# A change to a kernel

A Trainium2 kernel in Tile for eight cores. Each change is traced through the code before it is run; then its result is given, and at the end why.

## The inputs

From the reference program:

~~~python
D_MODEL = 2048
BATCH = 1
SEQ = 256
DEPTH = 1
CHUNK = 64
EPS = 1e-6
PLE_DIM = 256
POOL_WINDOWS = (2, 4, 8, 16)
POOL_WIDTH = D_MODEL // 2
POOL_GROUP_DIM = POOL_WIDTH // len(POOL_WINDOWS)
SGU_BLOCK = 128
SGU_GROUPS = 8
SGU_WIDTH = D_MODEL // 2
SGU_GROUP_DIM = SGU_WIDTH // SGU_GROUPS
N_IN = POOL_WIDTH + 2 * SGU_WIDTH
N_EXPERT_GROUPS = 4
EXPERTS_PER_GROUP = 8
N_EXPERTS = N_EXPERT_GROUPS * EXPERTS_PER_GROUP
TOP_K_EXPERT = 2
D_EXPERT = D_MODEL // 4
MOE_BLOCK_ROWS = 256
kernel_name = "hybrid_pool_sgu_hmoe_block"
~~~

The reference program's inputs, by name, type and shape, before any split over the cores:

~~~text
x: bfloat16 [1, 256, 2048]
p: bfloat16 [1, 1, 256, 256]
g_mix: bfloat16 [1, 2048]
w_in: bfloat16 [1, 2048, 3072]
w_pool: bfloat16 [1, 4, 256, 256]
pool_scale: bfloat16 [1, 1024]
w_branch_a: bfloat16 [1, 1024, 2048]
sgu_ln_g: bfloat16 [1, 1024]
sgu_ln_b: bfloat16 [1, 1024]
w_spatial: bfloat16 [1, 8, 128, 128]
b_spatial: bfloat16 [1, 8, 128]
w_branch_b: bfloat16 [1, 1024, 2048]
w_merge_gate: bfloat16 [1, 2048, 4096]
b_merge_gate: bfloat16 [1, 4096]
w_out: bfloat16 [1, 2048, 2048]
g_ffn: bfloat16 [1, 2048]
w_router_group: bfloat16 [1, 2048, 4]
b_router_group: bfloat16 [1, 4]
w_router_expert: bfloat16 [1, 4, 2048, 8]
b_router_expert: bfloat16 [1, 4, 8]
w_exp_gate: bfloat16 [1, 32, 2048, 512]
w_exp_up: bfloat16 [1, 32, 2048, 512]
w_exp_down: bfloat16 [1, 32, 512, 2048]
g_ple: bfloat16 [1, 2048]
w_ple_gate: bfloat16 [1, 2048, 2048]
b_ple_gate: bfloat16 [1, 2048]
w_ple_up: bfloat16 [1, 256, 2048]
g_final: bfloat16 [2048]
~~~

## The kernel

This version passes the check below. Parts that the changes do not touch are left out, as marked.

~~~python
import numpy as np
import concourse.bass as bass
from concourse import mybir
from concourse.masks import make_identity
BF = mybir.dt.bfloat16
FH = mybir.dt.float16
F32 = mybir.dt.float32
U32 = mybir.dt.uint32
ACT = mybir.ActivationFunctionType
OP = mybir.AluOpType
AX = mybir.AxisListType
ALL = ("core_a", "core_b", "hbm")
GROUPS = [list(range(8))]
D = 2048
EPS = 1e-6
SQD = float(D) ** 0.5
CAP = 64
def input_shard_spec():
    return {
        "w_branch_a": (None, None, ALL),
        "w_branch_b": (None, None, ALL),
        "w_out": (None, None, ALL),
        "w_ple_gate": (None, None, ALL),
        "w_ple_up": (None, None, ALL),
        "b_ple_gate": (None, ALL),
        "g_ffn": (None, ALL),
        "g_ple": (None, ALL),
        "g_final": (ALL,),
        "sgu_ln_g": (None, ALL),
        "sgu_ln_b": (None, ALL),
        "w_spatial": (None, ALL, None, None),
        "b_spatial": (None, ALL, None),
        "w_router_group": (None, ALL, None),
        "w_router_expert": (None, None, ALL, None),
# ... lines 35 to 37 left out
    }
def _pool_tables():
    t = np.zeros((4, 256, 256), np.float32)
    for g, w in enumerate((2, 4, 8, 16)):
        for i in range(256):
            lo = max(0, i - w + 1)
            t[g, lo : i + 1, i] = 1.0 / min(i + 1, w)
            t[g, i, i] -= 1.0
    return t
def kernel(tc, ins, outs):
    nc = tc.nc
    out = outs[0]
    pid_s = nc.sync.partition_id()
    pool_tab = nc.inline_tensor(_pool_tables().reshape(4 * 256, 256).astype(np.float16), name="pool_tab")
    sel_np = np.broadcast_to(
        (np.arange(8)[:, None, None] * 4 + np.arange(4)[None, None, :]).astype(np.float32),
        (8, 128, 4),
    ).copy()
    sel_tab = nc.inline_tensor(sel_np.reshape(8 * 128, 4), name="sel_tab")
    with (
        tc.sbuf_pool(name="wp", bufs=1) as wp,
        tc.sbuf_pool(name="sb", bufs=1) as sb,
        tc.psum_pool(name="ps", bufs=8) as psp,
    ):
        def ps(name, dt=F32):
            return psp.tile([128, 512 if dt == F32 else 1024], dt, name=name, tag="ps")
        mhalf = sb.tile([128, 2], F32, name="mhalf")
        nc.vector.memset(mhalf[:], -0.5)
        def rsqrt(dst, src, eps):
            w = dst.shape[1]
            nc.vector.tensor_scalar(dst, src, eps, None, OP.add)
            nc.gpsimd.tensor_tensor(dst, dst, mhalf[:, 0:w], OP.pow)
        from concourse.mybir import DependencyClass, DependencyInfo, DependencyReason
        paced = []
        INFLIGHT = 3
        def load(dst, src, pace=True):
            d = nc.sync.dma_start(out=dst, in_=src)
            if pace:
                if len(paced) >= INFLIGHT:
                    tc.add_manual_dep(
                        d.ins,
                        paced[-INFLIGHT].ins.name,
                        DependencyInfo(DependencyClass.Sync, DependencyReason.DATA),
                        reason="bounded number of bulk loads in flight",
                    )
                paced.append(d)
            return d
        RING = 13
        def ring(name):
            return wp.tile([128, 16, 256], BF, name=name, tag="ring", bufs=RING)
        rows = lambda ap: ap.rearrange("(r p) -> r p", p=128)
        vec = sb.tile([40, 128], BF, name="vec")
        nc.vector.memset(vec[:], 0.0)
        nc.scalar.dma_start(out=vec[0:16, :], in_=rows(ins["g_mix"][0]))
        xt = sb.tile([128, 2, D], BF, name="xt", tag="act8", bufs=5)
        for i in range(2):
            load(xt[:, i, :], ins["x"][0, i * 128 : (i + 1) * 128, :])
        win = ins["w_in"][0].rearrange("(j p) n -> p j n", p=128)
        wva = ring("wva")
        wu_in = ring("wu_in")
        load(wva[:, :, 0:128], win[:, :, bass.ds(pid_s * 128 + 2048, 128)])
        load(wva[:, :, 128:256], win[:, :, bass.ds(pid_s * 128, 128)])
        load(wu_in[:, :, 0:128], win[:, :, bass.ds(pid_s * 128 + 1024, 128)])
        small = [
            (vec[16:17, :], rows(ins["sgu_ln_g"][0])),
            (vec[17:18, :], rows(ins["sgu_ln_b"][0])),
            (vec[34:35, :], ins["b_spatial"][0]),
        ]
        wsp = sb.tile([128, 128], BF, name="wsp")
        small.append((wsp[:], ins["w_spatial"][0, 0]))
        bt = sb.tile([128, 2, 256], FH, name="bt")
        small.append(
            (
                bt[:],
                pool_tab[:, :].rearrange("(g i p) n -> p g i n", g=4, p=128)[:, bass.ds(pid_s // 2, 1)].squeeze(1),
            )
        )
        small.append((vec[36:38, :], rows(ins["b_merge_gate"][0, bass.ds(pid_s * 256, 256)])))
        small.append((vec[38:40, :], rows(ins["b_merge_gate"][0, bass.ds(pid_s * 256 + 2048, 256)])))
        for a, b in small:
            load(a, b, pace=False)
        wmg_d = ins["w_merge_gate"][0].rearrange("(j p) n -> p j n", p=128)
        wmg = [ring("wmg0"), ring("wmg1")]
        for q in range(2):
            for hf in range(2):
                load(
                    wmg[q][:, hf * 8 : hf * 8 + 8, :],
                    wmg_d[:, hf * 8 : hf * 8 + 8, bass.ds(pid_s * 256 + 2048 * q, 256)],
                )
        xs = sb.tile([128, 2, 256], BF, name="xs")
        wr = sb.tile([128, 2, 36], BF, name="wr")
        pt = sb.tile([128, 2, 256], BF, name="pt", tag="t1", bufs=4)
        wpu = sb.tile([128, 2, 256], BF, name="wpu", tag="t1", bufs=4)
        perm4 = sb.tile([128, 4], F32, name="perm4")
        small = [
            (vec[18:26, :], rows(ins["pool_scale"][0])),
            (vec[26:28, :], rows(ins["g_ffn"][0])),
            (vec[28:30, :], rows(ins["g_ple"][0])),
            (vec[30:32, :], rows(ins["g_final"])),
            (vec[32:34, :], rows(ins["b_ple_gate"][0])),
            (vec[35:36, 0:4], ins["b_router_group"][:, :]),
            (vec[35:36, 4:36], ins["b_router_expert"][:, :, :].rearrange("a g e -> a (g e)")),
            (xs[:], ins["x"][0].rearrange("(i p) n -> p i n", p=128)[:, :, bass.ds(pid_s * 256, 256)]),
            (wr[:, :, 0:4], ins["w_router_group"][0].rearrange("(m p) g -> p m g", p=128)),
        ]
        for m in range(2):
            small.append(
                (
                    wr[:, m, 4:36].rearrange("p (g e) -> p g e", g=4),
                    ins["w_router_expert"][0, :, m * 128 : (m + 1) * 128, :].rearrange("g p e -> p g e"),
                )
            )
        small += [
            (pt[:], ins["p"][0, 0].rearrange("(i p) n -> p i n", p=128)),
            (wpu[:], ins["w_ple_up"][0].rearrange("(k p) n -> p k n", p=128)),
            (perm4[:], sel_tab[:, :].rearrange("(c p) n -> p c n", p=128)[:, bass.ds(pid_s, 1)].squeeze(1)),
        ]
        for a, b in small:
            load(a, b, pace=False)
        wpl = sb.tile([128, 8, 256], BF, name="wpl")
        load(wpl[:], ins["w_pool"][0].rearrange("g (i p) n -> p (g i) n", p=128))
        wab = ring("wab")
        wba, wbb = wab[:, 0:8, :], wab[:, 8:16, :]
        load(wba, ins["w_branch_a"][0].rearrange("(k p) n -> p k n", p=128))
        load(wbb, ins["w_branch_b"][0].rearrange("(k p) n -> p k n", p=128))
        wo = ring("wo")
        for hf in range(2):
            load(
                wo[:, hf * 8 : hf * 8 + 8, :],
                ins["w_out"][0].rearrange("(k p) n -> p k n", p=128)[:, hf * 8 : hf * 8 + 8, :],
            )
        wgd, wud, wdd = ins["w_exp_gate"][0], ins["w_exp_up"][0], ins["w_exp_down"][0]
        gu = [[[None] * 2 for _ in range(2)] for _ in range(4)]
        for q in range(2):
            for kh in range(2):
                for w, src in ((0, wgd), (1, wud)):
                    for e in (2 * q, 2 * q + 1):
                        t = ring(f"gu{e}{w}{kh}")[:].rearrange("p a b -> p (a b)").rearrange("p (k n) -> p k n", n=512)
                        for hf in range(2):
                            r0 = kh * 1024 + hf * 512
                            load(
                                t[:, hf * 4 : hf * 4 + 4, :],
                                src[e, r0 : r0 + 512].rearrange("(j p) n -> p j n", p=128),
                            )
                        gu[e][w][kh] = t
        wdn = []
        for n in range(4):
            pair = []
            for q in range(2):
                t = ring(f"d{n}{q}")[:].rearrange("p a b -> p (a b)").rearrange("p (h k n) -> p h k n", h=2, n=512)
                for hh in range(2):
                    load(
                        t[:, hh],
                        wdd[2 * q + hh].rearrange("(j p) n -> p j n", p=128)[:, :, n * 512 : (n + 1) * 512],
                    )
                pair.append(t)
            wdn.append(pair)
        wpg = ring("wpg")
        for hf in range(2):
            load(
                wpg[:, hf * 8 : hf * 8 + 8, :],
                ins["w_ple_gate"][0].rearrange("(k p) n -> p k n", p=128)[:, hf * 8 : hf * 8 + 8, :],
            )
        identf = sb.tile([128, 128], F32, name="identf")
        make_identity(nc, identf[:])
        ident = sb.tile([128, 128], BF, name="ident")
        nc.vector.tensor_copy(ident[:], identf[:])
        ones = sb.tile([128, 128], BF, name="ones")
        nc.vector.memset(ones[:], 1.0)
        onesf = sb.tile([128, 128], F32, name="onesf")
        nc.vector.memset(onesf[:], 1.0)
        ustr = sb.tile([128, 128], BF, name="ustr")
        nc.gpsimd.affine_select(
            out=ustr[:], in_=ones[:], compare_op=OP.is_gt, fill=0.0, base=0, pattern=[[1, 128]], channel_multiplier=-1
        )
        io64i = sb.tile([128, CAP], mybir.dt.int32, name="io64i")
        nc.gpsimd.iota(io64i[:], pattern=[[1, CAP]], base=0, channel_multiplier=0)
        io64 = sb.tile([128, CAP], F32, name="io64")
        nc.vector.tensor_copy(io64[:], io64i[:])
        iogi = sb.tile([128, 4, 8], mybir.dt.int32, name="iogi")
        nc.gpsimd.iota(iogi[:], pattern=[[1, 4], [0, 8]], base=0, channel_multiplier=0)
        iog = sb.tile([128, 32], F32, name="iog")
        nc.vector.tensor_copy(iog[:], iogi[:].rearrange("p a b -> p (a b)"))
        pgm = ps("pgm", BF)
        nc.tensor.transpose(pgm[:, 0:16], vec[0:16, :], ident[0:16, 0:16])
        gmixT = sb.tile([128, 16], F32, name="gmixT")
        nc.vector.tensor_scalar(gmixT[:], pgm[:, 0:16], SQD, None, OP.mult)
        hT = sb.tile([128, 16, 256], FH, name="hT", tag="act8", bufs=5)
        for jj in range(4):
# ... lines 227 to 233 left out
            for j4 in range(4):
                j = jj * 4 + j4
                if j4 % 2:
                    nc.scalar.activation(
                        hT[:, j, :], pT[:, j4 * 256 : j4 * 256 + 256], ACT.Copy, scale=gmixT[:, j : j + 1]
                    )
                else:
                    nc.vector.tensor_scalar(
                        hT[:, j, :], pT[:, j4 * 256 : j4 * 256 + 256], gmixT[:, j : j + 1], None, OP.mult
                    )
        ssx = sb.tile([128, 2], F32, name="ssx")
        junk = sb.tile([128, 2, D], BF, name="junk", tag="act8", bufs=5)
        nc.scalar.activation(junk[:, 0, :], xt[:, 0, :], ACT.Square, accum_out=ssx[:, 0:1])
        nc.vector.scalar_tensor_tensor(
            junk[:, 1, :], xt[:, 1, :], 1.0, xt[:, 1, :], OP.mult, OP.mult, accum_out=ssx[:, 1:2]
        )
        rsx = sb.tile([128, 2], F32, name="rsx")
        rsqrt(rsx[:], ssx[:], D * EPS)
        prx = ps("prx")
        dg = sb.tile([128, 2, 128], F32, name="dg", tag="j1", bufs=2)
        for i in range(2):
            nc.vector.tensor_scalar(dg[:, i, :], identf[:], rsx[:, i : i + 1], None, OP.mult)
            nc.tensor.matmul(prx[:, i * 128 : (i + 1) * 128], lhsT=onesf[:], rhs=dg[:, i, :], start=True, stop=True)
        rxb = sb.tile([128, 256], F32, name="rxb")
        nc.vector.tensor_copy(rxb[:], prx[:, 0:256])
        pvec = ps("pvec", BF)
        nc.tensor.transpose(pvec[:, 0:40], vec[:], ident[0:40, 0:40])
        vt = sb.tile([128, 40], F32, name="vt")
        nc.vector.tensor_copy(vt[:], pvec[:, 0:40])
        gsc = sb.tile([128, 4], F32, name="gsc")
# ... lines 264 to 268 left out
        bmgh = sb.tile([128, 4], F32, name="bmgh")
        nc.vector.tensor_scalar(bmgh[:], vt[:, 36:40], 0.5, None, OP.mult)
        def row_bcast(dst, r):
            nc.tensor.matmul(
                dst, lhsT=ident[0:40, r : r + 1].to_broadcast([40, 128]), rhs=vec[:], start=True, stop=True
            )
        nc.vector.memset(wsp[0:64, 64:128], 0.0)
        pws = ps("pws", BF)
        nc.tensor.transpose(pws[:, 0:128], wsp[:], ident[:])
        wsT = sb.tile([128, 128], BF, name="wsT")
        nc.vector.tensor_copy(wsT[:], pws[:, 0:128])
        pbb = ps("pbb")
        nc.tensor.matmul(pbb[:, 0:128], lhsT=ones[:], rhs=wsT[:], start=True, stop=True)
        row_bcast(pbb[:, 128:256], 34)
        bsb = sb.tile([128, 128], F32, name="bsb")
        nc.vector.tensor_copy(bsb[:], pbb[:, 128:256])
        BB = sb.tile([128, 128], F32, name="BB")
        nc.vector.scalar_tensor_tensor(BB[:], pbb[:, 0:128], lnbT, bsb[:], OP.mult, OP.add)
        gv = sb.tile([128, 2, 128], F32, name="gv", tag="j1", bufs=2)
        st = sb.tile([128, 2, 2], F32, name="st")
        asb = sb.tile([128, 2, 128], FH, name="asb")
        junk3 = sb.tile([128, 128], F32, name="junk3")
        for i in range(2):
            pva = ps("pva")
            for k in range(16):
                nc.tensor.matmul(
                    pva[:, 0:256], lhsT=hT[:, k, i * 128 : (i + 1) * 128], rhs=wva[:, k, :], start=(k == 0), stop=(k == 15)
                )
            nc.scalar.activation(
                gv[:, i, :], pva[:, 0:128], ACT.Gelu_apprx_tanh, scale=rsx[:, i : i + 1], accum_out=st[:, i, 0:1]
            )
            nc.vector.tensor_scalar(asb[:, i, :], pva[:, 128:256], rsx[:, i : i + 1], None, OP.mult)
            nc.vector.scalar_tensor_tensor(
                junk3[:], gv[:, i, :], 1.0, gv[:, i, :], OP.mult, OP.mult, accum_out=st[:, i, 1:2]
            )
        stA = sb.tile([128, 8, 4], F32, name="stA")
        with tc.collective(replica_groups=GROUPS, shared_outs=[stA[:]], sems=1) as cc:
            n = cc.remote_dma_broadcast_einops(
                stA[:], st[:].rearrange("p a b -> p (a b)"), remote_sem=cc.sems[0], repeat="R p f -> S p R f"
            )
            cc.wait_inc(cc.sems[0], n, acquire=[stA[:]])
        pp = ps("pp")
        for i in range(2):
            nc.tensor.matmul(pp[:, 0:256], lhsT=asb[:, i, :], rhs=bt[:, i, :], start=(i == 0), stop=(i == 1))
        poolT = sb.tile([128, 256], FH, name="poolT")
        nc.vector.tensor_copy(poolT[:], pp[:, 0:256])
        agp = sb.tile([128, 8, 256], FH, name="agp", tag="act8", bufs=5)
        with tc.collective(replica_groups=GROUPS, shared_outs=[agp[:]], sems=1) as cc:
            n = cc.remote_dma_broadcast_einops(agp[:], poolT[:], remote_sem=cc.sems[0], repeat="R p f -> S p R f")
            cc.wait_inc(cc.sems[0], n, acquire=[agp[:]])
        pu = ps("pu")
        for k in range(16):
            nc.tensor.matmul(pu[:, 0:256], lhsT=wu_in[:, k, 0:128], rhs=hT[:, k, :], start=(k == 0), stop=(k == 15))
        uT = sb.tile([128, 256], F32, name="uT")
        nc.vector.tensor_tensor(uT[:], pu[:, 0:256], rxb[:], OP.mult)
        nc.scalar.activation(uT[:], uT[:], ACT.Gelu_apprx_tanh)
        stS = sb.tile([128, 4], F32, name="stS")
        nc.vector.tensor_reduce(stS[:], stA[:].rearrange("p r f -> p f r"), AX.X, OP.add)
        mus = sb.tile([128, 2, 2], F32, name="mus")
        nc.vector.tensor_scalar(mus[:], stS[:].rearrange("p (i s) -> p i s", s=2), 1.0 / 1024, None, OP.mult)
        var = sb.tile([128, 2], F32, name="var")
# ... lines 330 to 332 left out
        rsv = sb.tile([128, 2], F32, name="rsv")
        rsqrt(rsv[:], var[:], EPS)
        vn = sb.tile([128, 2, 128], FH, name="vn")
        pvm = ps("pvm")
        for i in range(2):
            nc.vector.tensor_scalar(vn[:, i, :], gv[:, i, :], mus[:, i, 0:1], rsv[:, i : i + 1], OP.subtract, OP.mult)
            nc.tensor.matmul(pvm[:, i * 128 : (i + 1) * 128], lhsT=vn[:, i, :], rhs=wsT[:], start=True, stop=True)
        sg1 = sb.tile([128, 256], F32, name="sg1", tag="j1", bufs=2)
        sguT = sb.tile([128, 256], FH, name="sguT")
        for i in range(2):
            sl = slice(i * 128, (i + 1) * 128)
            nc.vector.scalar_tensor_tensor(sg1[:, sl], pvm[:, sl], lngT, BB[:], OP.mult, OP.add)
        nc.vector.tensor_tensor(sguT[:], sg1[:], uT[:], OP.mult)
        ags = sb.tile([128, 8, 256], FH, name="ags", tag="act8", bufs=5)
        with tc.collective(replica_groups=GROUPS, shared_outs=[ags[:]], sems=1) as cc:
            n = cc.remote_dma_broadcast_einops(ags[:], sguT[:], remote_sem=cc.sems[0], repeat="R p f -> S p R f")
            cc.wait_inc(cc.sems[0], n, acquire=[ags[:]])
        gt = sb.tile([128, 4, 256], FH, name="gt")
        for q in range(4):
            pg = ps("pg")
            for k in range(16):
                nc.tensor.matmul(
                    pg[:, 0:256],
                    lhsT=wmg[q // 2][:, k, (q % 2) * 128 : (q % 2) * 128 + 128],
                    rhs=hT[:, k, :],
                    start=(k == 0),
                    stop=(k == 15),
                )
            zg = sb.tile([128, 256], F32, name="zg", tag="j1", bufs=2)
            nc.vector.tensor_tensor(zg[:], pg[:, 0:256], rxb[:], OP.mult)
            nc.scalar.activation(gt[:, q, :], zg[:], ACT.Tanh, bias=bmgh[:, q : q + 1], scale=0.5)
        ypT = sb.tile([128, 8, 256], FH, name="ypT", tag="act8", bufs=5)
        for g in range(4):
# ... lines 366 to 379 left out
        mt = sb.tile([128, 2, 256], FH, name="mt", tag="t1", bufs=4)
        ta = sb.tile([128, 2, 256], F32, name="ta", tag="f2", bufs=3)
        tb = sb.tile([128, 2, 256], F32, name="tb", tag="f2", bufs=3)
        for (w, src, t, q0) in ((wba, ypT, ta, 0), (wbb, ags, tb, 2)):
            py = ps("py")
# ... lines 385 to 402 left out
        agm = sb.tile([128, 8, 512], FH, name="agm", tag="act8", bufs=5)
        with tc.collective(replica_groups=GROUPS, shared_outs=[agm[:]], sems=1) as cc:
            n = cc.remote_dma_broadcast_einops(
                agm[:], mt[:].rearrange("p a b -> p (a b)"), remote_sem=cc.sems[0], repeat="R p f -> S p R f"
            )
            cc.wait_inc(cc.sems[0], n, acquire=[agm[:]])
        rb = sb.tile([128, 896], F32, name="rb")
        for lo, rws in ((0, (26, 27, 30, 31)), (512, (32, 33, 35))):
# ... lines 411 to 416 left out
        gffnb, gfinb, bpleb, rbias = rb[:, 0:256], rb[:, 256:512], rb[:, 512:768], rb[:, 768:804]
        wrg = sb.tile([128, 2, 36], F32, name="wrg")
# ... lines 419 to 426 left out
        pTs = sb.tile([128, 2, 256], BF, name="pTs", tag="t1", bufs=4)
# ... lines 428 to 438 left out
        pup = sb.tile([128, 512], F32, name="pup")
# ... lines 440 to 450 left out
        x1 = sb.tile([128, 2, 256], F32, name="x1")
# ... lines 452 to 454 left out
        xg = sb.tile([128, 2, 256], BF, name="xg", tag="t1", bufs=4)
        for i in range(2):
            nc.vector.tensor_tensor(xg[:, i, :], x1[:, i, :], gffnb, OP.mult)
        lgp = sb.tile([128, 2, 37], F32, name="lgp")
        junk4 = sb.tile([128, 256], F32, name="junk4", tag="j1", bufs=2)
# ... lines 460 to 467 left out
        x1T = sb.tile([128, 512], F32, name="x1T")
# ... lines 469 to 480 left out
        agx = sb.tile([128, 8, 512], BF, name="agx", tag="act8", bufs=5)
        agl = sb.tile([128, 8, 74], F32, name="agl")
        with tc.collective(replica_groups=GROUPS, shared_outs=[agx[:], agl[:]], sems=2) as cc:
# ... lines 484 to 488 left out
            )
            cc.wait_inc(cc.sems[0], n0, acquire=[agx[:]])
            cc.wait_inc(cc.sems[1], n1, acquire=[agl[:]])
        L = sb.tile([128, 2, 37], F32, name="L")
        nc.vector.tensor_reduce(L[:].rearrange("p a b -> p (a b)"), agl[:].rearrange("p r f -> p f r"), AX.X, OP.add)
        rsh = sb.tile([128, 2], F32, name="rsh")
        rsqrt(rsh[:], L[:, :, 36], D * EPS)
        lgt = sb.tile([128, 2, 40], F32, name="lgt")
        nc.vector.memset(lgt[:], -1e30)
        gm = sb.tile([128, 2, 8], F32, name="gm")
        gi = sb.tile([128, 2, 8], U32, name="gi")
        gif = sb.tile([128, 2], F32, name="gif")
        ngm = sb.tile([128, 2], F32, name="ngm")
        gs = sb.tile([128, 2], F32, name="gs")
        pen = sb.tile([128, 2, 32], F32, name="pen")
        em = sb.tile([128, 2, 8], F32, name="em")
        ei = sb.tile([128, 2, 8], U32, name="ei")
        eif = sb.tile([128, 2, 2], F32, name="eif")
        junk5 = sb.tile([128, 4], F32, name="junk5")
# ... lines 508 to 528 left out
        m12 = sb.tile([128, 2, 2, 4], F32, name="m12")
# ... lines 530 to 532 left out
        msel = sb.tile([128, 2, 4], BF, name="msel")
# ... lines 534 to 538 left out
        pos = sb.tile([128, 2, 4], F32, name="pos")
        nc.vector.tensor_copy(pos[:].rearrange("p a b -> p (a b)"), ppos[:, 0:8])
        ed = sb.tile([128, 2], F32, name="ed")
        nc.vector.tensor_tensor(ed[:], em[:, :, 1], em[:, :, 0], OP.subtract)
        nc.scalar.activation(ed[:], ed[:], ACT.Exp)
        wts = sb.tile([128, 2, 2], F32, name="wts")
# ... lines 545 to 547 left out
        mrs = sb.tile([128, 2, 4], F32, name="mrs")
        wsel = sb.tile([128, 2, 4], F32, name="wsel")
# ... lines 550 to 555 left out
        P = sb.tile([128, 2, 4 * CAP], BF, name="P")
        W = sb.tile([128, 2, 4 * CAP], BF, name="W")
# ... lines 558 to 563 left out
        XT = sb.tile([128, 16, 256], BF, name="XT", tag="act8", bufs=5)
        for r in range(8):
            pX = ps("pX")
            for m in range(2):
                for i in range(2):
# ... lines 569 to 574 left out
                    )
            dst = XT[:, 2 * r : 2 * r + 2, :].rearrange("p a b -> p (a b)")
            if r % 2:
                nc.scalar.copy(dst, pX[:])
            else:
                nc.vector.tensor_copy(dst, pX[:])
        pS = ps("pS", BF)
        for q in range(2):
# ... lines 583 to 586 left out
        S = sb.tile([128, 2, 256], BF, name="S")
        nc.vector.tensor_copy(S[:].rearrange("p a b -> p (a b)"), pS[:, 0:512])
        hid = sb.tile([128, 2, 512], BF, name="hid")
        hidT = sb.tile([128, 2, 4, 128], BF, name="hidT")
        sil = sb.tile([128, 512], F32, name="sil", tag="f2", bufs=3)
# ... lines 592 to 610 left out
        y = sb.tile([128, 2, D], BF, name="y", tag="act8", bufs=5)
        mo = sb.tile([128, 16, 256], BF, name="mo", tag="act8", bufs=5)
        for n in range(4):
            for q in range(2):
# ... lines 615 to 624 left out
                if q:
                    nc.scalar.copy(y[:, q, n * 512 : (n + 1) * 512], pyd[:])
                else:
                    nc.vector.tensor_copy(y[:, q, n * 512 : (n + 1) * 512], pyd[:])
            for d2 in range(2):
                pm = ps("pm")
                for m in range(2):
                    dt = n * 4 + d2 * 2 + m
                    for q in range(2):
                        nc.tensor.matmul(
                            pm[:, m * 256 : (m + 1) * 256],
                            lhsT=y[:, q, dt * 128 : (dt + 1) * 128],
                            rhs=S[:, q, :],
                            start=(q == 0),
                            stop=(q == 1),
                        )
                dst = mo[:, n * 4 + d2 * 2 : n * 4 + d2 * 2 + 2, :].rearrange("p a b -> p (a b)")
                if d2:
                    nc.scalar.copy(dst, pm[:])
                else:
                    nc.vector.tensor_copy(dst, pm[:])
        a2a = sb.tile([128, 8, 512], BF, name="a2a", tag="act8", bufs=5)
        with tc.collective(replica_groups=GROUPS, shared_outs=[a2a[:]], sems=1) as cc:
            n = cc.remote_dma_broadcast_einops(
                a2a[:],
                mo[:].rearrange("p (s a) b -> p s (a b)", s=8),
                remote_sem=cc.sems[0],
                rearrange="R p S f -> S p R f",
            )
            cc.wait_inc(cc.sems[0], n, acquire=[a2a[:]])
        pacc = ps("pacc")
        for r in range(8):
            nc.tensor.matmul(pacc[:], lhsT=ident[:], rhs=a2a[:, r, :], start=(r == 0), stop=(r == 7))
        x2T = sb.tile([128, 512], F32, name="x2T")
        nc.vector.tensor_tensor(x2T[:], pacc[:], x1T[:], OP.add)
        x2g = sb.tile([128, 2, 256], BF, name="x2g", tag="t1", bufs=4)
        sq2 = sb.tile([128, 512], BF, name="sq2", tag="t1", bufs=4)
        for m in range(2):
            nc.vector.tensor_scalar(x2g[:, m, :], x2T[:, m * 256 : (m + 1) * 256], gpleT(m), None, OP.mult)
        nc.scalar.activation(sq2[:], x2T[:], ACT.Square)
        pss = ps("pss")
        for i in range(2):
# ... lines 667 to 674 left out
        ss2 = sb.tile([128, 2], F32, name="ss2")
        nc.vector.tensor_copy(ss2[:], pss[:, 0:2])
        ag2 = sb.tile([128, 8, 512], BF, name="ag2", tag="act8", bufs=5)
        ag2s = sb.tile([128, 8, 2], F32, name="ag2s")
        with tc.collective(replica_groups=GROUPS, shared_outs=[ag2[:], ag2s[:]], sems=2) as cc:
            n0 = cc.remote_dma_broadcast_einops(
                ag2[:], x2g[:].rearrange("p a b -> p (a b)"), remote_sem=cc.sems[0], repeat="R p f -> S p R f"
            )
            n1 = cc.remote_dma_broadcast_einops(
                ag2s[:], ss2[:], remote_sem=cc.sems[1], repeat="R p f -> S p R f"
            )
            cc.wait_inc(cc.sems[0], n0, acquire=[ag2[:]])
            cc.wait_inc(cc.sems[1], n1, acquire=[ag2s[:]])
        px2 = ps("px2")
        for i in range(2):
# ... lines 690 to 694 left out
                )
        x2 = sb.tile([128, 512], F32, name="x2", tag="f2", bufs=3)
        nc.vector.tensor_copy(x2[:], px2[:])
        rs2 = sb.tile([128, 2], F32, name="rs2")
        nc.vector.tensor_reduce(rs2[:], ag2s[:].rearrange("p r f -> p f r"), AX.X, OP.add)
        rsqrt(rs2[:], rs2[:], D * EPS)
        pz = ps("pz")
        for i in range(2):
            for k in range(16):
                nc.tensor.matmul(
                    pz[:, i * 256 : (i + 1) * 256],
                    lhsT=ag2[:, k // 2, (k % 2) * 256 + i * 128 : (k % 2) * 256 + i * 128 + 128],
                    rhs=wpg[:, k, :],
                    start=(k == 0),
                    stop=(k == 15),
                )
        zt = sb.tile([128, 512], F32, name="zt", tag="f2", bufs=3)
        x3 = sb.tile([128, 512], F32, name="x3", tag="f2", bufs=3)
        ss3 = sb.tile([128, 2], F32, name="ss3")
        x3g = sb.tile([128, 512], BF, name="x3g", tag="t1", bufs=4)
        junk6 = sb.tile([128, 256], F32, name="junk6", tag="j1", bufs=2)
        for i in range(2):
            sl = slice(i * 256, (i + 1) * 256)
            nc.vector.scalar_tensor_tensor(zt[:, sl], pz[:, sl], rs2[:, i : i + 1], bpleb, OP.mult, OP.add)
            nc.scalar.activation(zt[:, sl], zt[:, sl], ACT.Tanh, scale=0.5)
            nc.vector.scalar_tensor_tensor(zt[:, sl], zt[:, sl], 1.0, pup[:, sl], OP.add, OP.mult)
            nc.vector.tensor_tensor(x3[:, sl], zt[:, sl], x2[:, sl], OP.add)
            nc.scalar.activation(junk6[:], x3[:, sl], ACT.Square, accum_out=ss3[:, i : i + 1])
            nc.vector.tensor_tensor(x3g[:, sl], x3[:, sl], gfinb, OP.mult)
        ag3 = sb.tile([128, 8, 512], BF, name="ag3", tag="act8", bufs=5)
        ag3s = sb.tile([128, 8, 2], F32, name="ag3s")
        with tc.collective(replica_groups=GROUPS, shared_outs=[ag3[:], ag3s[:]], sems=2) as cc:
            n0 = cc.remote_dma_broadcast_einops(
                ag3[:], x3g[:], remote_sem=cc.sems[0], repeat="R p f -> S p R f"
            )
            n1 = cc.remote_dma_broadcast_einops(
                ag3s[:], ss3[:], remote_sem=cc.sems[1], repeat="R p f -> S p R f"
            )
            cc.wait_inc(cc.sems[0], n0, acquire=[ag3[:]])
            cc.wait_inc(cc.sems[1], n1, acquire=[ag3s[:]])
        rs3 = sb.tile([128, 2], F32, name="rs3")
        nc.vector.tensor_reduce(rs3[:], ag3s[:].rearrange("p r f -> p f r"), AX.X, OP.add)
        rsqrt(rs3[:], rs3[:], D * EPS)
        ot = sb.tile([128, 2, D], BF, name="ot", tag="act8", bufs=5)
        for i in range(2):
            src = ag3[:, :, i * 256 : (i + 1) * 256]
            dst = ot[:, i, :].rearrange("p (r n) -> p r n", r=8)
            if i:
                nc.scalar.activation(dst, src, ACT.Copy, scale=rs3[:, i : i + 1])
            else:
                nc.vector.tensor_scalar(dst, src, rs3[:, i : i + 1], None, OP.mult)
            nc.sync.dma_start(out=out[0, i * 128 : (i + 1) * 128, :], in_=ot[:, i, :])
~~~

## The check

Each version is built for the chip and then run in the instruction-level simulator with its race detector on. The run must end, and the outputs must be finite and agree with the reference within bounds. A version can fail by a data race, a semaphore race, a deadlock, NaN or inf, wrong values, a read of memory that it has not written, or a refusal by the build. The simulator fills memory that was never written with NaN and refuses most reads of bytes that still belong to an earlier tile. Tile gives a tile its slot at its first write; tiles of one tag take their slots in the order in which the code first writes them, while other ready work may be reordered; a deadlock over slots is found when the kernel is built. The race detector takes semaphore waits and drains, with what follows from them, as order. Queue order serves between TensorE's matmuls and transposes, except in the row-tile case below; on another engine it does not order a compute instruction's write after an earlier compute instruction's read, whatever the distance. It also counts as data races, when nothing orders them, two engines on one PSUM bank and 32-partition quadrant, reads included; two matmuls from different row tiles of one tiling mode into one bank and quadrant; and two Pool instructions in which different Q7 cores both read or both write the same 16 partitions, the cores being counted from each operand's start partition. A wait on an engine's compute instruction covers its earlier compute instructions. Most reads of SBUF or PSUM bytes last written under another tensor's name are refused, padding included.

## Change 1, to the kernel above

~~~diff
--- before.py
+++ after.py
@@ -57,7 +57,8 @@
     with (
         tc.sbuf_pool(name="wp", bufs=1) as wp,
         tc.sbuf_pool(name="sb", bufs=1) as sb,
-        tc.psum_pool(name="ps", bufs=8) as psp,
+        tc.psum_pool(name="ps", bufs=7) as psp,
+        tc.psum_pool(name="psw", bufs=1) as psw,
     ):
         def ps(name, dt=F32):
             return psp.tile([128, 512 if dt == F32 else 1024], dt, name=name, tag="ps")
@@ -67,6 +68,12 @@
             w = dst.shape[1]
             nc.vector.tensor_scalar(dst, src, eps, None, OP.add)
             nc.gpsimd.tensor_tensor(dst, dst, mhalf[:, 0:w], OP.pow)
+        junkw = sb.tile([128, 512], BF, name="junkw")
+        nc.gpsimd.memset(junkw[:], 0.0)
+        pwarm = psw.tile([128, 512], F32, name="pwarm")
+        def warm(n):
+            for _ in range(n):
+                nc.tensor.matmul(pwarm[:], lhsT=junkw[:, 0:128], rhs=junkw[:], start=True, stop=True)
         from concourse.mybir import DependencyClass, DependencyInfo, DependencyReason
         paced = []
         INFLIGHT = 3
@@ -98,38 +105,24 @@
         load(wva[:, :, 0:128], win[:, :, bass.ds(pid_s * 128 + 2048, 128)])
         load(wva[:, :, 128:256], win[:, :, bass.ds(pid_s * 128, 128)])
         load(wu_in[:, :, 0:128], win[:, :, bass.ds(pid_s * 128 + 1024, 128)])
-        small = [
-            (vec[16:17, :], rows(ins["sgu_ln_g"][0])),
-            (vec[17:18, :], rows(ins["sgu_ln_b"][0])),
-            (vec[34:35, :], ins["b_spatial"][0]),
-        ]
         wsp = sb.tile([128, 128], BF, name="wsp")
-        small.append((wsp[:], ins["w_spatial"][0, 0]))
         bt = sb.tile([128, 2, 256], FH, name="bt")
-        small.append(
-            (
-                bt[:],
-                pool_tab[:, :].rearrange("(g i p) n -> p g i n", g=4, p=128)[:, bass.ds(pid_s // 2, 1)].squeeze(1),
-            )
-        )
-        small.append((vec[36:38, :], rows(ins["b_merge_gate"][0, bass.ds(pid_s * 256, 256)])))
-        small.append((vec[38:40, :], rows(ins["b_merge_gate"][0, bass.ds(pid_s * 256 + 2048, 256)])))
-        for a, b in small:
-            load(a, b, pace=False)
-        wmg_d = ins["w_merge_gate"][0].rearrange("(j p) n -> p j n", p=128)
-        wmg = [ring("wmg0"), ring("wmg1")]
-        for q in range(2):
-            for hf in range(2):
-                load(
-                    wmg[q][:, hf * 8 : hf * 8 + 8, :],
-                    wmg_d[:, hf * 8 : hf * 8 + 8, bass.ds(pid_s * 256 + 2048 * q, 256)],
-                )
         xs = sb.tile([128, 2, 256], BF, name="xs")
         wr = sb.tile([128, 2, 36], BF, name="wr")
         pt = sb.tile([128, 2, 256], BF, name="pt", tag="t1", bufs=4)
         wpu = sb.tile([128, 2, 256], BF, name="wpu", tag="t1", bufs=4)
         perm4 = sb.tile([128, 4], F32, name="perm4")
         small = [
+            (vec[16:17, :], rows(ins["sgu_ln_g"][0])),
+            (vec[17:18, :], rows(ins["sgu_ln_b"][0])),
+            (vec[34:35, :], ins["b_spatial"][0]),
+            (wsp[:], ins["w_spatial"][0, 0]),
+            (
+                bt[:],
+                pool_tab[:, :].rearrange("(g i p) n -> p g i n", g=4, p=128)[:, bass.ds(pid_s // 2, 1)].squeeze(1),
+            ),
+            (vec[36:38, :], rows(ins["b_merge_gate"][0, bass.ds(pid_s * 256, 256)])),
+            (vec[38:40, :], rows(ins["b_merge_gate"][0, bass.ds(pid_s * 256 + 2048, 256)])),
             (vec[18:26, :], rows(ins["pool_scale"][0])),
             (vec[26:28, :], rows(ins["g_ffn"][0])),
             (vec[28:30, :], rows(ins["g_ple"][0])),
@@ -148,24 +141,40 @@
                 )
             )
         small += [
+            (perm4[:], sel_tab[:, :].rearrange("(c p) n -> p c n", p=128)[:, bass.ds(pid_s, 1)].squeeze(1)),
             (pt[:], ins["p"][0, 0].rearrange("(i p) n -> p i n", p=128)),
             (wpu[:], ins["w_ple_up"][0].rearrange("(k p) n -> p k n", p=128)),
-            (perm4[:], sel_tab[:, :].rearrange("(c p) n -> p c n", p=128)[:, bass.ds(pid_s, 1)].squeeze(1)),
         ]
-        for a, b in small:
-            load(a, b, pace=False)
+        def some(n):
+            for _ in range(min(n, len(small))):
+                load(*small.pop(0), pace=False)
+        some(5)
+        wmg_d = ins["w_merge_gate"][0].rearrange("(j p) n -> p j n", p=128)
+        wmg = [ring("wmg0"), ring("wmg1")]
+        for q in range(2):
+            for hf in range(2):
+                load(
+                    wmg[q][:, hf * 8 : hf * 8 + 8, :],
+                    wmg_d[:, hf * 8 : hf * 8 + 8, bass.ds(pid_s * 256 + 2048 * q, 256)],
+                )
+                some(2)
         wpl = sb.tile([128, 8, 256], BF, name="wpl")
         load(wpl[:], ins["w_pool"][0].rearrange("g (i p) n -> p (g i) n", p=128))
+        some(2)
         wab = ring("wab")
         wba, wbb = wab[:, 0:8, :], wab[:, 8:16, :]
         load(wba, ins["w_branch_a"][0].rearrange("(k p) n -> p k n", p=128))
+        some(2)
         load(wbb, ins["w_branch_b"][0].rearrange("(k p) n -> p k n", p=128))
+        some(2)
         wo = ring("wo")
         for hf in range(2):
             load(
                 wo[:, hf * 8 : hf * 8 + 8, :],
                 ins["w_out"][0].rearrange("(k p) n -> p k n", p=128)[:, hf * 8 : hf * 8 + 8, :],
             )
+            some(1)
+        some(9)
         wgd, wud, wdd = ins["w_exp_gate"][0], ins["w_exp_up"][0], ins["w_exp_down"][0]
         gu = [[[None] * 2 for _ in range(2)] for _ in range(4)]
         for q in range(2):
@@ -192,12 +201,6 @@
                     )
                 pair.append(t)
             wdn.append(pair)
-        wpg = ring("wpg")
-        for hf in range(2):
-            load(
-                wpg[:, hf * 8 : hf * 8 + 8, :],
-                ins["w_ple_gate"][0].rearrange("(k p) n -> p k n", p=128)[:, hf * 8 : hf * 8 + 8, :],
-            )
         identf = sb.tile([128, 128], F32, name="identf")
         make_identity(nc, identf[:])
         ident = sb.tile([128, 128], BF, name="ident")
@@ -249,6 +252,30 @@
         )
         rsx = sb.tile([128, 2], F32, name="rsx")
         rsqrt(rsx[:], ssx[:], D * EPS)
+        warm(10)
+        gv = sb.tile([128, 2, 128], F32, name="gv", tag="j1", bufs=2)
+        st = sb.tile([128, 2, 2], F32, name="st")
+        asb = sb.tile([128, 2, 128], FH, name="asb")
+        junk3 = sb.tile([128, 128], F32, name="junk3")
+        for i in range(2):
+            pva = ps("pva")
+            for k in range(16):
+                nc.tensor.matmul(
+                    pva[:, 0:256], lhsT=hT[:, k, i * 128 : (i + 1) * 128], rhs=wva[:, k, :], start=(k == 0), stop=(k == 15)
+                )
+            nc.scalar.activation(
+                gv[:, i, :], pva[:, 0:128], ACT.Gelu_apprx_tanh, scale=rsx[:, i : i + 1], accum_out=st[:, i, 0:1]
+            )
+            nc.vector.tensor_scalar(asb[:, i, :], pva[:, 128:256], rsx[:, i : i + 1], None, OP.mult)
+            nc.vector.scalar_tensor_tensor(
+                junk3[:], gv[:, i, :], 1.0, gv[:, i, :], OP.mult, OP.mult, accum_out=st[:, i, 1:2]
+            )
+        stA = sb.tile([128, 8, 4], F32, name="stA")
+        with tc.collective(replica_groups=GROUPS, shared_outs=[stA[:]], sems=1) as cc:
+            n = cc.remote_dma_broadcast_einops(
+                stA[:], st[:].rearrange("p a b -> p (a b)"), remote_sem=cc.sems[0], repeat="R p f -> S p R f"
+            )
+            cc.wait_inc(cc.sems[0], n, acquire=[stA[:]])
         prx = ps("prx")
         dg = sb.tile([128, 2, 128], F32, name="dg", tag="j1", bufs=2)
         for i in range(2):
@@ -284,29 +311,6 @@
         nc.vector.tensor_copy(bsb[:], pbb[:, 128:256])
         BB = sb.tile([128, 128], F32, name="BB")
         nc.vector.scalar_tensor_tensor(BB[:], pbb[:, 0:128], lnbT, bsb[:], OP.mult, OP.add)
-        gv = sb.tile([128, 2, 128], F32, name="gv", tag="j1", bufs=2)
-        st = sb.tile([128, 2, 2], F32, name="st")
-        asb = sb.tile([128, 2, 128], FH, name="asb")
-        junk3 = sb.tile([128, 128], F32, name="junk3")
-        for i in range(2):
-            pva = ps("pva")
-            for k in range(16):
-                nc.tensor.matmul(
-                    pva[:, 0:256], lhsT=hT[:, k, i * 128 : (i + 1) * 128], rhs=wva[:, k, :], start=(k == 0), stop=(k == 15)
-                )
-            nc.scalar.activation(
-                gv[:, i, :], pva[:, 0:128], ACT.Gelu_apprx_tanh, scale=rsx[:, i : i + 1], accum_out=st[:, i, 0:1]
-            )
-            nc.vector.tensor_scalar(asb[:, i, :], pva[:, 128:256], rsx[:, i : i + 1], None, OP.mult)
-            nc.vector.scalar_tensor_tensor(
-                junk3[:], gv[:, i, :], 1.0, gv[:, i, :], OP.mult, OP.mult, accum_out=st[:, i, 1:2]
-            )
-        stA = sb.tile([128, 8, 4], F32, name="stA")
-        with tc.collective(replica_groups=GROUPS, shared_outs=[stA[:]], sems=1) as cc:
-            n = cc.remote_dma_broadcast_einops(
-                stA[:], st[:].rearrange("p a b -> p (a b)"), remote_sem=cc.sems[0], repeat="R p f -> S p R f"
-            )
-            cc.wait_inc(cc.sems[0], n, acquire=[stA[:]])
         pp = ps("pp")
         for i in range(2):
             nc.tensor.matmul(pp[:, 0:256], lhsT=asb[:, i, :], rhs=bt[:, i, :], start=(i == 0), stop=(i == 1))
@@ -642,7 +646,7 @@
                 if d2:
                     nc.scalar.copy(dst, pm[:])
                 else:
-                    nc.vector.tensor_copy(dst, pm[:])
+                    last_mo = nc.vector.tensor_copy(dst, pm[:])
         a2a = sb.tile([128, 8, 512], BF, name="a2a", tag="act8", bufs=5)
         with tc.collective(replica_groups=GROUPS, shared_outs=[a2a[:]], sems=1) as cc:
             n = cc.remote_dma_broadcast_einops(
@@ -652,6 +656,19 @@
                 rearrange="R p S f -> S p R f",
             )
             cc.wait_inc(cc.sems[0], n, acquire=[a2a[:]])
+        wpg = ring("wpg")
+        for hf in range(2):
+            d = load(
+                wpg[:, hf * 8 : hf * 8 + 8, :],
+                ins["w_ple_gate"][0].rearrange("(k p) n -> p k n", p=128)[:, hf * 8 : hf * 8 + 8, :],
+            )
+            tc.add_manual_dep(
+                d.ins,
+                last_mo.ins.name,
+                DependencyInfo(DependencyClass.Sync, DependencyReason.DATA),
+                reason="the gate weights load behind the expert exchange",
+            )
+        warm(16)
         pacc = ps("pacc")
         for r in range(8):
             nc.tensor.matmul(pacc[:], lhsT=ident[:], rhs=a2a[:, r, :], start=(r == 0), stop=(r == 7))
@@ -695,52 +712,62 @@
                 )
         x2 = sb.tile([128, 512], F32, name="x2", tag="f2", bufs=3)
         nc.vector.tensor_copy(x2[:], px2[:])
+        warm(13)
         rs2 = sb.tile([128, 2], F32, name="rs2")
         nc.vector.tensor_reduce(rs2[:], ag2s[:].rearrange("p r f -> p f r"), AX.X, OP.add)
         rsqrt(rs2[:], rs2[:], D * EPS)
-        pz = ps("pz")
+        zt = sb.tile([128, 512], F32, name="zt", tag="f2", bufs=3)
+        x3 = sb.tile([128, 512], F32, name="x3", tag="f2", bufs=3)
+        x3g = sb.tile([128, 2, 258], BF, name="x3g")
+        ag3 = [sb.tile([128, 8, 258], BF, name=f"ag3{i}") for i in range(2)]
+        junk6 = sb.tile([128, 256], F32, name="junk6", tag="j1", bufs=2)
+        pz = [ps("pz0"), ps("pz1")]
         for i in range(2):
             for k in range(16):
                 nc.tensor.matmul(
-                    pz[:, i * 256 : (i + 1) * 256],
+                    pz[i][:, 0:256],
                     lhsT=ag2[:, k // 2, (k % 2) * 256 + i * 128 : (k % 2) * 256 + i * 128 + 128],
                     rhs=wpg[:, k, :],
                     start=(k == 0),
                     stop=(k == 15),
                 )
-        zt = sb.tile([128, 512], F32, name="zt", tag="f2", bufs=3)
-        x3 = sb.tile([128, 512], F32, name="x3", tag="f2", bufs=3)
-        ss3 = sb.tile([128, 2], F32, name="ss3")
-        x3g = sb.tile([128, 512], BF, name="x3g", tag="t1", bufs=4)
-        junk6 = sb.tile([128, 256], F32, name="junk6", tag="j1", bufs=2)
         for i in range(2):
             sl = slice(i * 256, (i + 1) * 256)
-            nc.vector.scalar_tensor_tensor(zt[:, sl], pz[:, sl], rs2[:, i : i + 1], bpleb, OP.mult, OP.add)
+            nc.vector.scalar_tensor_tensor(zt[:, sl], pz[i][:, 0:256], rs2[:, i : i + 1], bpleb, OP.mult, OP.add)
             nc.scalar.activation(zt[:, sl], zt[:, sl], ACT.Tanh, scale=0.5)
             nc.vector.scalar_tensor_tensor(zt[:, sl], zt[:, sl], 1.0, pup[:, sl], OP.add, OP.mult)
             nc.vector.tensor_tensor(x3[:, sl], zt[:, sl], x2[:, sl], OP.add)
-            nc.scalar.activation(junk6[:], x3[:, sl], ACT.Square, accum_out=ss3[:, i : i + 1])
-            nc.vector.tensor_tensor(x3g[:, sl], x3[:, sl], gfinb, OP.mult)
-        ag3 = sb.tile([128, 8, 512], BF, name="ag3", tag="act8", bufs=5)
-        ag3s = sb.tile([128, 8, 2], F32, name="ag3s")
-        with tc.collective(replica_groups=GROUPS, shared_outs=[ag3[:], ag3s[:]], sems=2) as cc:
-            n0 = cc.remote_dma_broadcast_einops(
-                ag3[:], x3g[:], remote_sem=cc.sems[0], repeat="R p f -> S p R f"
-            )
-            n1 = cc.remote_dma_broadcast_einops(
-                ag3s[:], ss3[:], remote_sem=cc.sems[1], repeat="R p f -> S p R f"
-            )
-            cc.wait_inc(cc.sems[0], n0, acquire=[ag3[:]])
-            cc.wait_inc(cc.sems[1], n1, acquire=[ag3s[:]])
+            nc.scalar.activation(
+                junk6[:], x3[:, sl], ACT.Square, accum_out=x3g[:, i, 256:258].bitcast(F32)
+            )
+            nc.vector.tensor_tensor(x3g[:, i, 0:256], x3[:, sl], gfinb, OP.mult)
+        with tc.collective(replica_groups=GROUPS, shared_outs=[ag3[0][:], ag3[1][:]], sems=2) as cc:
+            ns = [
+                cc.remote_dma_broadcast_einops(
+                    ag3[i][:], x3g[:, i, :], remote_sem=cc.sems[i], repeat="R p f -> S p R f"
+                )
+                for i in range(2)
+            ]
+            for i in range(2):
+                cc.wait_inc(cc.sems[i], ns[i], acquire=[ag3[i][:]])
         rs3 = sb.tile([128, 2], F32, name="rs3")
-        nc.vector.tensor_reduce(rs3[:], ag3s[:].rearrange("p r f -> p f r"), AX.X, OP.add)
-        rsqrt(rs3[:], rs3[:], D * EPS)
         ot = sb.tile([128, 2, D], BF, name="ot", tag="act8", bufs=5)
         for i in range(2):
-            src = ag3[:, :, i * 256 : (i + 1) * 256]
-            dst = ot[:, i, :].rearrange("p (r n) -> p r n", r=8)
-            if i:
-                nc.scalar.activation(dst, src, ACT.Copy, scale=rs3[:, i : i + 1])
-            else:
-                nc.vector.tensor_scalar(dst, src, rs3[:, i : i + 1], None, OP.mult)
+            nc.vector.tensor_reduce(
+                rs3[:, i : i + 1], ag3[i][:, :, 256:258].bitcast(F32).rearrange("p r f -> p f r"), AX.X, OP.add
+            )
+            rsqrt(rs3[:, i : i + 1], rs3[:, i : i + 1], D * EPS)
+            nc.vector.tensor_scalar(
+                ot[:, i, 0:1536].rearrange("p (r n) -> p r n", r=6),
+                ag3[i][:, 0:6, 0:256],
+                rs3[:, i : i + 1],
+                None,
+                OP.mult,
+            )
+            nc.scalar.activation(
+                ot[:, i, 1536:2048].rearrange("p (r n) -> p r n", r=2),
+                ag3[i][:, 6:8, 0:256],
+                ACT.Copy,
+                scale=rs3[:, i : i + 1],
+            )
             nc.sync.dma_start(out=out[0, i * 128 : (i + 1) * 128, :], in_=ot[:, i, :])
~~~

### Trace

1. Hunks in order.
 - PSUM pool `ps` goes from 8 to 7 bufs; new pool `psw` with 1.
 - New `junkw` (bf16, 512), `pwarm` (one bank), `warm(n)`.
 - Small loads merged into one list, drained by `some(n)` between bulk loads; `wmg` rings move after `some(5)`.
 - `wpg` leaves the early load list.
 - `gv`, `st`, `asb`, `pva` and the `stA` collective move ahead of `prx`/`dg`; both `gv` and `dg` have tag `j1`.
 - `last_mo` names a copy; `wpg` loads after the `a2a` collective with a manual dependency; `warm(16)`, later `warm(13)`.
 - Tail: `pz` becomes two tiles; `x3g` is `[128,2,258]`, `ag3` a list of two `[128,8,258]`; sums of squares travel in columns 256:258 as F32; `ss3`, `ag3s` vanish; the scaling is split 6+2 ranks.

2. PSUM space. An F32 tile of 512 columns is 2 KiB, one bank. 7 + 1 = 8 banks, exactly the eight the Trainium skill's PSUM page gives. In the printed lines at most two or three `ps` tiles are open together: `pz0` and `pz1`, or `pyd` and `pm`. Lines 592 to 610 and some others are left out, so their number of open banks cannot be counted. No printed line needs an eighth.

3. `pwarm`. Writer: `nc.tensor.matmul(pwarm[:], lhsT=junkw[:, 0:128], rhs=junkw[:], start=True, stop=True)`. K=128, M=128, N=512, bf16 inputs, F32 output in one bank: legal. Does anything collide in that bank? Only TensorE writes it, always from the full-array tile, and nobody reads it; queue order serves between these writes. `junkw` is filled by `nc.gpsimd.memset` in SBUF before the first matmul in code, so the read is a tracked dependency. Zeros give finite sums.

4. Small loads. List length: 7 (first group) + 9 (`pool_scale` to `wr[:, :, 0:4]`) + 2 (router experts) + 3 (`perm4`, `pt`, `wpu`) = 21. Drained: `some(5)` → 5; four times `some(2)` in the `wmg` loops → 13; after `wpl` → 15; after `wba` → 17; after `wbb` → 19; two `some(1)` → 21; `some(9)` pops nothing, because `min(9, 0)` is 0. No entry is lost. Every load is traced before its reader (`pvec`, `wsp` memset, `bt` in `pp`), and `vec` is memset first. `pt` is still written before `wpu` in tag `t1`.

5. Could a small load be stuck behind a ring slot? Rings before `gu`: `wva`, `wu_in`, `wmg0`, `wmg1`, `wab`, `wo` = 6 of 13. All 21 small loads precede the 14th ring tile, the first that must wait for a release.

6. Ring order with `wpg` moved. Tiles: 6 + 16 + 8 = 30, then `wpg` as the 31st, as before. It needs one of the slots used by the expert weights, whose last readers precede it. The manual dependency is `tc.add_manual_dep(d.ins, last_mo.ins.name, ...)`, the same direction as in `load`: `d` waits. After the loops `last_mo` is the copy of n=3, d2=0. Is there a cycle? That copy needs `y`, `S` and the down weights, never `wpg`. The pace edge points to loads of `wdn`, also earlier. The first `wpg` reader is the `pz` matmul, later still.

7. Moved first block. `pva` reads `hT`, `wva` and `rsx`, all written above it; `lnbT`, `wsT` and `rxb` are not used in it. `st` columns 0 and 1 are filled for i=0 and i=1 before the broadcast. The `stA` collective keeps its own semaphore and remains the first collective on every core.

8. Tag `j1`, 2 slots. First writes are now `gv`, `dg`, `sg1`, then `zg` four times, then `junk4` and `junk6`. `gv` takes one slot and is read until `vn`; `dg` takes the other and is freed after the two `prx` matmuls. `sg1` needs one slot: `dg`'s is free without any later code, and `gv`'s last read, the `vn` lines, also precedes `sg1`. There is no cycle. Each `zg` ends with its Tanh.

9. SBUF total per partition, rounding tiles to 32 B. Tagged: ring 13·8192 = 106496; `act8` 40960; `t1` 4096; `j1` 2048; `f2` 6144; together 159744. Printed single tiles before the change add to about 41792 (`wpl` 4096, `rb` 3584, `agl` 2368, seven of 2048 including `gt`, `hid`, `hidT`, `x1`, `x1T`, `x2T`, `pup`, and the small ones). That makes 201536. Added: `junkw` 1024, `x3g` 1032 → 1056, `ag3` 2·4128 = 8256; removed: `ss3` 32, `ag3s` 64. New total 211776. The Trainium skill's SBUF page gives about 208 KiB usable, about 212,800 B. The margin is about 1,000 B. It fits on printed tiles; an allocation in left-out lines could spend it.

10. `ag3` names. Pool `sb` has one buf per tag unless the tile passes its own `bufs=`. Do both tiles share a tag? `name=f"ag3{i}"` gives `ag30` and `ag31`. Were the default tag one for both, the second would wait for the first inside one collective. Distinct explicit names point to distinct tags.

11. Bitcasts. `x3g[:, i, 256:258]` begins at byte 512 for i=0 and 516+512 = 1028 for i=1, both multiples of 4, meeting the element-alignment rule. Row 1032 B is 258 F32 words. In `ag3[i]` the rank step of 258 bf16 becomes 129 F32, offset 128. The rearranged view is `[128,1,8]` and reduces to `[128,1]`, matching `rs3[:, i : i + 1]`. The writer is `accum_out` on ScalarE; VectorE writes 0:256, disjoint bytes. All 258 columns are written before `x3g[:, i, :]` is sent.

12. The F32 sum travels as two bf16 elements. Its low half may hold a bf16 NaN pattern. A DMA without a cast moves bytes, and the sender and receiver are both bf16, so the F32 comes back whole. Only a NaN test on the moved elements would object; arithmetic never reads columns 256:258 as bf16, since the scaling takes `0:256`.

13. Collective. Each semaphore gets one broadcast and one wait: `cc.sems[i]`, `ns[i]`, `acquire=[ag3[i][:]]`. Shapes 258 → 8×258 agree.

14. Tail values. `pz[i][:, 0:256]` is read with `rs2[:, i]`, and the halves sit in separate banks, so DVE reading `pz0` cannot meet PE writing `pz1`. `ot` columns 0:1536 are ranks 0 to 5 and 1536:2048 ranks 6 and 7, the same layout as before. `rs3` columns are handled separately; the Pool `pow` takes `mhalf[:, 0:1]`. The output DMA depends on both engines' writes. `act8` merely loses `ag3`, and `t1` loses `x3g`.

15. Weighing. No printed line yields a fault. Residual risks are the margin of about 1,000 B, seven banks in unseen lines, and a NaN test on moved halves. The riskiest new access is the F32 sum inside bf16 `x3g`; `accum_out=x3g[:, i, 256:258].bitcast(F32)` with its 4-byte-aligned offsets and the matching bitcast on `ag3[i]` closes it. The forecast is that the version passes.

Verdict before the run: it passes the check (chance of passing: 83 in 100).

### Result

The version produced NaN or inf.

~~~text
concourse.bass_interp.WorkerFailure: Worker process crashed during simulation: 5 (exit code 1), 7 (exit code 1)
Worker 5 raised bass_rust.NonfiniteError: x3g_1216 has 2 nan elements, 0.006056201550387597%
(The other workers' errors are in this exception's `raised`, and on stderr.)
~~~

## Trying a fix

Step 12 found this fault. The share of `x3g_1216`, 0.006056 %, is 2 of 128·258 elements: one bf16 `x3g[:, i, :]` send. F32 tiles with bf16 views of the data cure both ends, `x3g` and `ag3`, and leave the packed send intact.

~~~diff
--- before.py
+++ after.py
@@ -719,6 +719,6 @@
         zt = sb.tile([128, 512], F32, name="zt", tag="f2", bufs=3)
         x3 = sb.tile([128, 512], F32, name="x3", tag="f2", bufs=3)
-        x3g = sb.tile([128, 2, 258], BF, name="x3g")
-        ag3 = [sb.tile([128, 8, 258], BF, name=f"ag3{i}") for i in range(2)]
+        x3g = sb.tile([128, 2, 129], F32, name="x3g")
+        ag3 = [sb.tile([128, 8, 129], F32, name=f"ag3{i}") for i in range(2)]
         junk6 = sb.tile([128, 256], F32, name="junk6", tag="j1", bufs=2)
         pz = [ps("pz0"), ps("pz1")]
@@ -739,7 +739,7 @@
             nc.vector.tensor_tensor(x3[:, sl], zt[:, sl], x2[:, sl], OP.add)
             nc.scalar.activation(
-                junk6[:], x3[:, sl], ACT.Square, accum_out=x3g[:, i, 256:258].bitcast(F32)
-            )
-            nc.vector.tensor_tensor(x3g[:, i, 0:256], x3[:, sl], gfinb, OP.mult)
+                junk6[:], x3[:, sl], ACT.Square, accum_out=x3g[:, i, 128:129]
+            )
+            nc.vector.tensor_tensor(x3g[:, i, 0:128].bitcast(BF), x3[:, sl], gfinb, OP.mult)
         with tc.collective(replica_groups=GROUPS, shared_outs=[ag3[0][:], ag3[1][:]], sems=2) as cc:
             ns = [
@@ -755,10 +755,10 @@
         for i in range(2):
             nc.vector.tensor_reduce(
-                rs3[:, i : i + 1], ag3[i][:, :, 256:258].bitcast(F32).rearrange("p r f -> p f r"), AX.X, OP.add
+                rs3[:, i : i + 1], ag3[i][:, :, 128:129].rearrange("p r f -> p f r"), AX.X, OP.add
             )
             rsqrt(rs3[:, i : i + 1], rs3[:, i : i + 1], D * EPS)
             nc.vector.tensor_scalar(
                 ot[:, i, 0:1536].rearrange("p (r n) -> p r n", r=6),
-                ag3[i][:, 0:6, 0:256],
+                ag3[i][:, 0:6, 0:128].bitcast(BF),
                 rs3[:, i : i + 1],
                 None,
@@ -767,5 +767,5 @@
             nc.scalar.activation(
                 ot[:, i, 1536:2048].rearrange("p (r n) -> p r n", r=2),
-                ag3[i][:, 6:8, 0:256],
+                ag3[i][:, 6:8, 0:128].bitcast(BF),
                 ACT.Copy,
                 scale=rs3[:, i : i + 1],
~~~

The send now reads F32 words. A word of two bf16 values takes its exponent from the upper one, which is finite, and word 128 is the finite sum, so no element is NaN or inf. Byte layout and space stay the same: 1032 and 4128 bytes per partition. The new risk is the narrowing bitcast of strided slices, and any later fault that the stop at this send hid. Passing is likely. Chance of passing: 86 in 100.

The patched version passed the check.

The run bears out that sending F32 words ends the NaN stop, and that the narrowing bitcasts build. It does not test the moved loads, `warm` or the split tail singly, and the patched version was not run on a chip. The patch only quiets the check: the same bytes travel in the same layout. It gives up no part of the change, and no other printed BF tile holds an F32 sum.

## Why change 1 failed

The deciding rule is that a non-finite element stops the run at most reads of an operand, a broadcast's read of its source here among them, in the dtype of the view through which it is read, whatever its bytes mean to later readers. It follows from the message together with the passing run, which changes only the type view. The kernel before the change kept the sums in the F32 tiles `ss3` and `ag3s`.

On a chip the bytes would arrive intact, so only the checker objects (not run).

The trace in hindsight. Step 12 reached the exact place: "Its low half may hold a bf16 NaN pattern" and "Only a NaN test on the moved elements would object". It then closed on the soundness of the bytes, although the check lists NaN or inf as a failure. Step 15 kept such a test only as a residual risk beside a forecast of passing.

It also never counted how often the pattern arises. A low half reads as NaN or inf when bits 14 to 7 are all ones, about 1 value in 256 if the low mantissa bits are arbitrary. Eight cores, two slices and 128 rows give 2048 sums, so about 8 hits are expected and at least one is practically certain.

Step 15 named this access the riskiest but closed it with 4-byte alignment and the matching bitcast on `ag3[i]`, which say nothing about the bf16 reading by the broadcast in between.

The recounts of steps 4 and 6 hold (21 small loads, `wpg` as the 31st ring tile), and so does step 9's growth of 10240 bytes. The thin margin it named is the same in the patched version, since 129 × 4 = 258 × 2 bytes, and that version built.

To carry over. When a change packs fp32 values into a bf16 tile that a DMA or broadcast then reads as bf16, count how many low halves can have an all-ones exponent field, because this simulator tests the moved elements in the dtype of the view through which they are read. An F32 carrier with bf16 bitcasts at the points of use passed here; its words stay finite as long as the upper bf16 of each pair is finite.
